# A change to a kernel

A Trainium2 kernel in raw Bass. Each change is traced through the code before it is run; then its result is given, and at the end why.

## The inputs

From the reference program:

~~~python
D_MODEL = 1024
BATCH = 1
SEQ = 512
DEPTH = 2
GRID_W = 64
CTX_LEN = 256
HEAD_DIM = 64
MIX_HALF = D_MODEL // 2
N_MOD = 9
D_FF = ((8 * D_MODEL // 3 + 127) // 128) * 128
EPS = 1e-6
ROPE_THETA = 10000.0
NEG = -1e30
N_EVEN = (DEPTH + 1) // 2
N_ODD = DEPTH // 2
A_HEADS = MIX_HALF // HEAD_DIM
A_KV_HEADS = A_HEADS // 4
WINDOW = 128
A_BLOCK = 128
A_W = A_HEADS * HEAD_DIM
A_KV = A_KV_HEADS * HEAD_DIM
B_GROUPS = MIX_HALF // HEAD_DIM
B_CHUNK = 128
B_W = B_GROUPS * HEAD_DIM
EVEN_SPLIT = [A_W, A_W + A_KV, A_W + 2 * A_KV, A_W + 2 * A_KV + B_W]
EVEN_IN = A_W + 2 * A_KV + 2 * B_W
EVEN_MIX = A_W + B_W
POOL_WINDOWS = (2, 4, 8, 16)
C_GROUPS = len(POOL_WINDOWS)
C_W = MIX_HALF
C_GROUP_W = C_W // C_GROUPS
D_HEADS = MIX_HALF // HEAD_DIM
D_W = D_HEADS * HEAD_DIM
NA_ROWS = 8
NA_COLS = 16
ODD_SPLIT = [C_W, C_W + D_W, C_W + 2 * D_W]
ODD_IN = C_W + 3 * D_W
ODD_MIX = C_W + D_W
DEPTH_2 = 1
HEAD_DIM_2 = 128
DN_HEADS = D_MODEL // 256
CONV_WIDTH = 4
CHUNK = 64
def setup_inputs(seed=0):
    out = dict(first_inputs(seed))
    for name, value in second_inputs(seed + 1).items():
        if name != "x":
            out[name + "_2"] = value
    return out
def setup_inputs(seed=0):
    import zlib
    import numpy as np
    out = dict(_drawn_inputs(seed))
    spreads = {}
    factors = {'ctx': 2.836,
     'a_q_gain': 8.0,
     'a_k_gain': 8.0,
     'a_sink': 8.0,
     'b_v_gain': 7.67,
     'b_bias': 3.44,
     'c_scale': 2.851,
     'd_q_gain': 8.0,
     'd_k_gain': 8.0,
     'd_rpb': 8.0,
     'norm_w_2': 5.685,
     'dn_dt_bias_2': 8.0,
     'dn_norm_w_2': 8.0,
     'q_norm_w_2': 8.0,
     'k_norm_w_2': 8.0}
    for name, (base, spread) in spreads.items():
        noise = np.random.default_rng([zlib.crc32(name.encode()), seed]).standard_normal(out[name].shape)
        drawn = base * np.exp(spread * noise) if base else spread * noise
        out[name] = jnp.asarray(drawn.astype(out[name].dtype))
    for name, factor in factors.items():
        out[name] = (out[name] * factor).astype(out[name].dtype)
    return out
~~~

## The kernel

This version passes the check below. Parts that the changes do not touch are left out, as marked.

~~~python
import concourse.bass as bass
from concourse import mybir
import numpy as np
from contextlib import ExitStack
P = 128
D = 1024
KD = D // P
TX, TC = 512, 256
T = TX + TC
DFF = 2816
NJ = DFF // P
JA = 11
JB = NJ - JA
EPS = 1e-6
NEG = -1e30
NMOD = 9
# ... lines 17 to 26 stand in the diff
        self.head = head
        self.loops = (tiles - 1 - head) // 4 if tiles >= 12 and loop else 0
def plan():
    stages = []
    for f in range(4):
        tok = T if f < 3 else TX
        ffn = [Stage(f"ffn{f}_up_a", 2 * JA, KD, tok, head=2), Stage(f"ffn{f}_down_a", KD, JA, tok),
               Stage(f"ffn{f}_up_b", 2 * JB, KD, tok), Stage(f"ffn{f}_down_b", KD, JB, tok)]
# ... lines 35 to 46 left out
        s.first = n
        n += s.tiles
    return stages
def build(nc, t):
    f32, f32r = mybir.dt.float32, mybir.dt.float32r
    ALU, ACT, AX = mybir.AluOpType, mybir.ActivationFunctionType, mybir.AxisListType
    STAGES = plan()
    ST = {s.name: s for s in STAGES}
# ... lines 55 to 57 left out
    with ctx:
# ... lines 59 to 63 left out
        def sb(name, at, shape, dt=f32):
            return nc.alloc_sbuf_tensor_at(name, [P] + list(shape), dt, offset=at)
        def words(*shape):
            return 4 * int(np.prod(shape))
        H_AT = region(words(KD, T))
        ZH_AT = region(words(KD, T))
        ZL_AT = region(words(KD, T))
        RAW_AT = region(words(4, WMAX))
        WH_AT = region(words(2, WMAX))
        WL_AT = region(words(2, WMAX))
        R_SIZE = 24 * words(T)
        R_AT = region(R_SIZE)
        SCR_AT = region(words(4, T))
        def small(name, shape, dt=f32):
            return sb(name, region(words(*shape)), shape, dt)
# ... lines 79 to 85 left out
        ident = small("ident", [P])
# ... lines 87 to 92 left out
        amul = small("amul", [2, 3, KD, 2])
        ngain = small("ngain", [2, 3, KD])
        eps_c = small("eps_c", [4])
        scc = small("scc", [KD, 2])
        csc = small("csc", [KD, 2])
        cols = small("cols", [64])
        pickT = small("pickT", [2, P])
        nmx = small("nmx", [4])
# ... lines 101 to 107 stand in the diff
        hidh = sb("hidh", R_AT, [JA, T], f32r)
        hidl = sb("hidl", R_AT + words(JA, T), [JA, T], f32r)
        adaw = sb("adaw", R_AT, [4, KD, 512])
        xin = sb("xin", ZH_AT, [6, D])
        adarow = sb("adarow", ZL_AT, [2, 512])
        adab = sb("adab", ZL_AT + words(2, 512), [2, NMOD * KD])
        ev = sb("ev", R_AT, [15, T])
# ... lines 115 to 135 left out
        pa = sb("pa", o3, [3, PADP])
        pcnt = sb("pcnt", SCR_AT, [4, TX])
        wpool = sb("wpool", o3 + words(3, PADP), [4, P])
        assert 3 * PADP + 4 * P <= 4 * T
        DW = TX + 4
        dn = sb("dn", R_AT, [12, DW])
        d2 = R_AT + words(12, DW)
# ... lines 143 to 151 stand in the diff
        assert d5 <= R_AT + R_SIZE, (d5 - R_AT)
        dmask = sb("dmask", SCR_AT, [9, P])
        wconv = sb("wconv", SCR_AT + words(9, P), [12, 4])
# ... lines 155 to 161 stand in the diff
        odnh = sb("odnh", R_AT, [4, TX], f32r)
        odnl = sb("odnl", R_AT + words(4, TX), [4, TX], f32r)
        dno = sb("dno", R_AT + words(8, DW), [4, TX])
        sw = R_AT + words(8, TX)
        sx = sb("sx", sw, [9, TX])
        s2 = sw + words(9, TX)
        svt = sb("svt", s2, [3, 4, P])
# ... lines 169 to 181 left out
        def S(name):
            if name not in made:
                made[name] = ctx.enter_context(nc.semaphore(name))
            return made[name]
        raw_loaded = [S(f"raw_loaded{c}") for c in range(4)]
        w_hi, w_lo, tile_done, drained = S("w_hi"), S("w_lo"), S("tile_done"), S("drained")
# ... lines 188 to 204 left out
        def load_tiles(sp, stage, src):
            b = stage.first
            w = stage.chunks * P
            def one(n, row):
                sp.wait_ge(w_lo, raw_free(n["v"]))
                sp.dma_start(raw[:, n["c"], 0:w], row).then_inc(raw_loaded[n["c"]], 16)
# ... lines 211 to 219 left out
        def run_tiles(eng, stage, one, done=0):
# ... lines 221 to 229 left out
        def split_hi(act, n, c, i):
            if i is None:
# ... lines 232 to 234 left out
                turn = n // 4
            else:
                w = STAGE_OF[c].chunks * P
                turn = i + c // 4
            act.wait_ge(raw_loaded[c % 4], turn * 16 + 16)
            act.wait_ge(tile_done, w_slot_free(n))
            nc.scalar.activation(wh[:, c % 2, 0:w], raw[:, c % 4, 0:w], ACT.Copy).then_inc(w_hi, 1)
        def split_lo(dve, n, c, i):
# ... lines 243 to 246 left out
            nc.vector.tensor_tensor(wl[:, c % 2, 0:w], raw[:, c % 4, 0:w], wh[:, c % 2, 0:w],
                                    ALU.subtract).then_inc(w_lo, 1)
        def products(pe, stage, xh, xl, chunk_ready=None):
# ... lines 250 to 265 left out
            if chunk_ready:
                pair = (stage.first, stage.first + 1)
# ... lines 268 to 299 left out
        def drain_residual(dve, stage, gate, norm=None):
            def use(n, k, c, i):
                dve.wait_ge(tile_done, sum_ready(n))
                for g, (s, e) in enumerate(segs(stage.tokens)):
                    a = psum[:, (c % 4) * 1024 + s:(c % 4) * 1024 + e]
                    col = gate(k, g)
# ... lines 306 to 329 left out
        def add_squares(dve, k, c, tokens):
# ... lines 331 to 334 left out
            else:
                dve.wait_ge(n_add, KD * k + c)
                nc.vector.tensor_tensor(s, s, scr[:, c % 2, 0:tokens], ALU.add).then_inc(n_add, 1)
# ... lines 338 to 343 left out
        def norm_act(act, k, tokens, scale, bias):
# ... lines 345 to 347 left out
            for c in range(KD):
# ... lines 349 to 354 left out
                nc.scalar.activation(zh[:, c, 0:tokens], scr[:, c % 2, 0:tokens], ACT.Copy).then_inc(n_hi, 1)
        def norm_dve(dve, k, tokens):
# ... lines 357 to 360 left out
            def scaled(c):
                nc.vector.tensor_tensor(scr[:, c % 2, 0:tokens], h[:, c, 0:tokens],
                                        root, ALU.mult).then_inc(n_t, 1)
            scaled(0)
            scaled(1)
            for c in range(KD):
                dve.wait_ge(n_hi, KD * k + c + 1)
                nc.vector.tensor_tensor(zl[:, c, 0:tokens], scr[:, c % 2, 0:tokens],
                                        zh[:, c, 0:tokens], ALU.subtract).then_inc(n_z, 1)
# ... lines 370 to 388 left out
        def ffn_pe(pe, f):
            k = NORM_OF_FFN[f]
            norm_pe(pe, k, ffn_parts(f)[0][0].tokens)
            for up, down, pairs in ffn_parts(f):
                products(pe, up, zh, zl, after_norm(pe, k) if pairs == f * NJ else None)
                pe.wait_ge(hid_done, pairs + up.tiles // 2)
                products(pe, down, hidh, hidl)
        def ffn_act(act, f):
            k, layer, s = NORM_OF_FFN[f], f // 2, 2 * (f % 2)
            tok = ffn_parts(f)[0][0].tokens
            split_hi(act, ST[f"ffn{f}_up_a"].first + 1, ST[f"ffn{f}_up_a"].first + 1, None)
            norm_act(act, k, tok, mulcol(layer, s), modcol(layer, 3 * s))
            for up, down, pairs in ffn_parts(f):
# ... lines 402 to 406 left out
                first = pairs == f * NJ
                act_tiles(act, up, silu, early=first)
                act_tiles(act, down, None if first else squares_of(act, k + 1, down))
        def ffn_dve(dve, f):
            k, layer, s = NORM_OF_FFN[f], f // 2, 2 * (f % 2)
            tok = ffn_parts(f)[0][0].tokens
            split_lo(dve, ST[f"ffn{f}_up_a"].first + 1, ST[f"ffn{f}_up_a"].first + 1, None)
            norm_dve(dve, k, tok)
            for up, down, pairs in ffn_parts(f):
                first = pairs == f * NJ
                def hidden(n, j, c, i):
# ... lines 418 to 420 left out
                    if i is None:
                        pair, jj = pairs + j // 2, j // 2
                        oh, ol = hidh[:, jj:jj + 1, 0:tok], hidl[:, jj:jj + 1, 0:tok]
                    else:
                        jj = i * 2 + (c - up.first) // 2
                        pair = i * 2 + (pairs + (c - up.first) // 2)
# ... lines 427 to 429 left out
                    dve.wait_ge(silu_done, pair + 1)
                    nc.vector.tensor_tensor(p, scr[:, b:b + 1, 0:tok],
                                            acc(c, tok).rearrange("p (a n) -> p a n", a=1),
                                            ALU.mult).then_inc(drained, 2)
                    dve.wait_ge(drained, n + 5)
                    nc.vector.tensor_copy(oh, p).then_inc(hid_hi, 1)
                    dve.wait_ge(hid_hi, pair + 1)
                    nc.vector.tensor_tensor(ol, p, oh, ALU.subtract).then_inc(hid_done, 1)
# ... lines 438 to 440 left out
        def bc(ap, shape):
            return ap.unsqueeze(2).to_broadcast(shape)
        def mid(ap, n):
            return ap.unsqueeze(1).to_broadcast([P, n, ap.shape[-1]])
        chain = {}
        def link(eng, name, ins):
            chain[name] = chain.get(name, 0) + 1
            ins.then_inc(S(name + "_chain"), 1)
            eng.wait_ge(S(name + "_chain"), chain[name])
# ... lines 450 to 546 left out
        class Item:
            def __init__(self, src, tokens, gain, rope):
                self.src, self.tokens, self.gain, self.rope = src, tokens, gain, rope
        class Group:
            def __init__(self, number, items, width, mean, sq, rr):
                self.number, self.items, self.width, self.mean, self.sq, self.rr = number, items, width, mean, sq, rr
                self.tokens = max(it.tokens for it in items)
# ... lines 554 to 665 left out
        for hd in range(4):
# ... lines 667 to 673 left out
        class Unit:
            def __init__(self, keys, segs, vals, out, scale, s, pt, c0=0, sink=None, before=None):
                self.keys, self.segs, self.vals, self.out, self.scale = keys, segs, vals, out, scale
                self.s, self.pt, self.c0, self.sink, self.before = s, pt, c0, sink, before
# ... lines 678 to 713 left out
        def att_act(act, name):
            us = units[name]
            for i in range(len(us) + 2):
# ... lines 717 to 732 left out
                if i >= 2 and len(us[i - 2].out) == 3:
# ... lines 734 to 736 left out
                    nc.scalar.activation(u.out[1], psum[r, O0 + u.u % 2 * 512:O0 + u.u % 2 * 512 + P],
                                         ACT.Copy).then_inc(at_hi, 1)
        def att_dve(dve, name, hi_before):
            us = units[name]
            for i in range(len(us) + 2):
                if i < len(us):
                    u = us[i]
                    w, k = len(u.vals) * P, u.u % 4
                    buf = u.s[:, u.u % 2, u.c0:u.c0 + w]
# ... lines 746 to 750 left out
                    for n, (c, cw, m) in enumerate(u.segs):
                        o = u.s[:, u.u % 2, c:c + cw]
                        if m is None:
                            ins = nc.vector.tensor_scalar(o, psum[:, c:c + cw], u.scale, None, ALU.mult)
                        else:
                            ins = nc.vector.scalar_tensor_tensor(o, psum[:, c:c + cw], u.scale, m,
# ... lines 757 to 759 left out
                    if u.sink is not None:
                        nc.vector.tensor_scalar(nmx[:, k:k + 1], nmx[:, k:k + 1], u.sink, -1.0,
                                                ALU.max, ALU.mult).then_inc(at_s, 1)
                    else:
                        nc.vector.tensor_scalar(nmx[:, k:k + 1], nmx[:, k:k + 1], -1.0, None,
                                                ALU.mult).then_inc(at_s, 1)
# ... lines 766 to 770 left out
                    nc.vector.tensor_scalar(buf, buf, rinv[:, k:k + 1], None, ALU.mult).then_inc(at_p, 1)
                if i >= 2:
# ... lines 773 to 775 left out
                    if len(u.out) == 3:
                        dve.wait_ge(at_hi, hi_before + i - 1)
                        nc.vector.tensor_tensor(u.out[2], a, u.out[1], ALU.subtract).then_inc(at_o, 1)
# ... lines 779 to 786 left out
        def even_pool(pool):
            pool.wait_ge(tile_done, sum_ready(EI.first - 1))
# ... lines 789 to 879 left out
        def even_dve(dve):
# ... lines 881 to 891 left out
            for a in range(6):
# ... lines 893 to 895 left out
                for g in range(2):
                    r = slice(64 * g, 64 * g + 64)
                    ins = nc.vector.tensor_tensor(b[r], mix[r, :, g, :], bbias[r], ALU.add)
                    link(dve, "dve", ins)
                nc.vector.tensor_tensor(b, b, ev[:, 7:11, a * P:(a + 1) * P], ALU.mult).then_inc(mx_d, 1)
                dve.wait_ge(mx_hi, a + 1)
                nc.vector.tensor_tensor(zl[:, 4:8, a * P:(a + 1) * P], b, zh[:, 4:8, a * P:(a + 1) * P],
                                        ALU.subtract).then_inc(cat_lo, 1)
# ... lines 904 to 912 left out
        def od_units():
            us = []
            for hd in range(8):
                r = slice(hd % 2 * 64, hd % 2 * 64 + 64)
                m = hd // 2
                for n in range(4):
# ... lines 919 to 921 left out
                    before = None
                    if n == 0:
                        def before(dve, hd=hd):
# ... lines 925 to 934 left out
        def odd_pool(pool):
            pool.wait_ge(n_z, KD * 5)
            pool.wait_ge(tile_done, sum_ready(OX.first - 1))
# ... lines 938 to 980 left out
        def odd_dve(dve):
# ... lines 982 to 987 left out
            def pool_group(n, g):
# ... lines 989 to 1003 left out
                nc.vector.tensor_tensor(ox[:, g, :], mean, ox[:, g, :], ALU.subtract).then_inc(pool_in, 1)
# ... lines 1005 to 1010 left out
            def pool_out(g):
                dve.wait_ge(pool_hi, g + 1)
                nc.vector.scalar_tensor_tensor(zl[:, g, 0:TX], psum[:, g * 512:g * 512 + TX],
                                               cols[:, CS + g:CS + g + 1], zh[:, g, 0:TX],
                                               ALU.mult, ALU.subtract).then_inc(pool_lo, 1)
# ... lines 1016 to 1019 left out
            drain_residual(dve, OO, lambda c, g: mod[:, 1, 5, c, g:g + 1], 5)
        DI, DZ = ST["dn_in"], ST["dn_z"]
        dn_loaded, conv_d, conv_s, ba_mm, ba_w, z_silu, gates_d, dn_fin, dn_hi, dn_lo = [S(x) for x in
            ("dn_loaded", "conv_done", "conv_silu", "ba_sum", "ba_split", "z_silu", "decay_done",
             "dn_gated", "dn_hi", "dn_lo")]
        s_zero = S("state_zero")
        BA0 = 1536
# ... lines 1027 to 1038 stand in the diff
            return bank(b).rearrange("p (h n) -> p h n", h=4)
        def dn_pool(pool):
            pool.wait_ge(n_z, KD * 7)
            pool.dma_start(dmask[:], t["c_dmask"]).then_inc(dn_loaded, 16)
# ... lines 1043 to 1210 stand in the diff
            products(pe, DZ, zh, zl)
            pe.wait_ge(drained, all_drained(DZ))
            pe.wait_ge(ba_w, 2)
            for a in range(4):
                s = slice(a * P, (a + 1) * P)
                for c in range(KD):
                    for j, (x, w) in enumerate(((zh, wbah), (zh, wbal), (zl, wbah))):
                        last = nc.tensor.matmul(psum[:, BA0 + a * NBA:BA0 + (a + 1) * NBA], x[:, c, s], w[:, c, :],
                                                start=(c == 0 and j == 0), stop=(c == KD - 1 and j == 2))
            last.then_inc(ba_mm, 1)
# ... lines 1221 to 1228 stand in the diff
        def dn_act(act):
            split_hi(act, DI.first + 1, DI.first + 1, None)
            norm_act(act, 6, TX, lambda c, g: cols[:, NW2 + c:NW2 + c + 1], lambda c, g: eps_c[:, 2:3])
            def conv_silu(m):
                act.wait_ge(conv_d, m + 1)
                nc.scalar.activation(dn[:, m, 4:DW], cacc[:, m % 2, :], ACT.Silu).then_inc(conv_s, 1)
            act_tiles(act, DI, lambda n, k, c, i: conv_silu(k - 1) if k else None, early=True)
            act.wait_ge(dn_loaded, 48)
            nc.scalar.activation(wbah[:], wba[:], ACT.Copy).then_inc(ba_w, 1)
# ... lines 1238 to 1241 left out
            heads_act(act, "dn_qk")
            act.wait_ge(ba_mm, 1)
            ba = psum[:, BA0:BA0 + 4 * NBA].rearrange("p (a n) -> p a n", a=4)
            row = lambda r: dncol[:, r, :].rearrange("p (a n) -> p a n", a=4)
            nc.scalar.activation(row(BETA), ba[:, :, 0:4], ACT.Sigmoid).then_inc(sp_s, 1)
            act.wait_ge(sp_d, 1)
# ... lines 1248 to 1255 stand in the diff
            nc.scalar.activation(odnh[:], dz[:], ACT.Copy).then_inc(dn_hi, 1)
        sp_s, sp_d = S("softplus_act"), S("softplus_dve")
        def dn_dve(dve):
            split_lo(dve, DI.first + 1, DI.first + 1, None)
            norm_dve(dve, 6, TX)
            dve.wait_ge(n_z, KD * 7)
            link(dve, "dve", nc.vector.memset(dn[:, :, 0:4], 0.0))
            def conv(n, m):
# ... lines 1264 to 1270 left out
                for j in range(1, 4):
                    ins = nc.vector.scalar_tensor_tensor(c, dn[:, m, 1 + j:1 + j + TX], wconv[:, m, j:j + 1], c,
# ... lines 1273 to 1275 left out
                ins.then_inc(conv_d, 1)
            drain_to(dve, DI, dn, lead=4, early=True, then=conv)
            drain_to(dve, DZ, dz)
            dve.wait_ge(ba_w, 1)
            nc.vector.tensor_tensor(wbal[:], wba[:], wbah[:], ALU.subtract).then_inc(ba_w, 1)
# ... lines 1281 to 1283 left out
            row = lambda r: dncol[:, r, :].rearrange("p (a n) -> p a n", a=4)
            dve.wait_ge(sp_s, 1)
            link(dve, "dve", nc.vector.tensor_tensor(row(SPX), ba[:, :, 4:8], mid(cols[:, DTB:DTB + 4], 4), ALU.add))
            link(dve, "dve", nc.vector.tensor_scalar(dncol[:, NAB, :], dncol[:, SPX, :], -1.0, None, ALU.mult))
            nc.vector.tensor_tensor(dncol[:, SPM, :], dncol[:, SPX, :], dncol[:, NAB, :], ALU.min).then_inc(sp_d, 1)
            link(dve, "dve", nc.vector.tensor_scalar(dncol[:, SPX, :], dncol[:, SPX, :], 0.0, -1.0, ALU.max, ALU.mult))
            dve.wait_ge(sp_s, 2)
            link(dve, "dve", nc.vector.tensor_tensor(dncol[:, SPX, :], dncol[:, SPX, :], dncol[:, SPE, :], ALU.subtract))
            nc.vector.memset(state[:, 0], 0.0).then_inc(s_zero, 1)
            ins = nc.vector.tensor_tensor(row(GG), row(SPX), mid(dncol[:, EAL, 0:4], 4), ALU.mult)
# ... lines 1294 to 1301 stand in the diff
            dve.wait_ge(z_silu, 1)
            nc.vector.tensor_tensor(dz[:], dz[:], dn[:, 0:4, 4:DW], ALU.mult).then_inc(dn_fin, 1)
            dve.wait_ge(dn_hi, 1)
            nc.vector.tensor_tensor(odnl[:], dz[:], odnh[:], ALU.subtract).then_inc(dn_lo, 1)
            dve.wait_ge(dn_lo, 1)
        SW = [ST[f"swa{hd}_in"] for hd in range(4)]
        sw_loaded, svt_tr, svt_cp = S("sw_loaded"), S("swv_transposed"), S("swv_copied")
        def sw_units(hd):
            us = []
            for n in range(4):
# ... lines 1312 to 1315 left out
                for j, (g, a) in enumerate(blocks):
                    if j and j % 4 and blocks[j - 1][0] == g:
                        q, k, c, w = keys.pop()
                        first = blocks[j - w // P][1]
# ... lines 1320 to 1331 left out
        for hd in range(4):
# ... lines 1333 to 1391 left out
        def tail_act(act):
# ... lines 1393 to 1396 left out
            nc.scalar.activation(osh[:], oswa[:], ACT.Copy).then_inc(os_hi, 1)
# ... lines 1398 to 1403 left out
            def upper(n, k, c, i):
                act.wait_ge(mg_d, k + 1)
                nc.scalar.activation(zh[:, k, 0:TX], gt[:, k, :], ACT.Copy).then_inc(mg_hi, 1)
            act_tiles(act, BS, upper)
            act_tiles(act, OU)
        def tail_dve(dve):
            drain_to(dve, SZ, szt)
            dve.wait_ge(sz_silu, 1)
            nc.vector.tensor_tensor(oswa[:], oswa[:], szt[:], ALU.mult).then_inc(sz_m, 1)
            dve.wait_ge(os_hi, 1)
            nc.vector.tensor_tensor(osl[:], oswa[:], osh[:], ALU.subtract).then_inc(os_lo, 1)
# ... lines 1415 to 1417 left out
            def gate_dn(n, k, c, i):
                dve.wait_ge(tile_done, sum_ready(n))
                nc.vector.tensor_tensor(gt[:, k, :], acc(c, TX), gt[:, k, :], ALU.mult).then_inc(drained, 1)
            dve_tiles(dve, BD, gate_dn)
            def gate_swa(n, k, c, i):
# ... lines 1423 to 1426 left out
                nc.vector.tensor_tensor(gt[:, k, :], gt[:, k, :], gt[:, 8 + k, :], ALU.add).then_inc(mg_d, 1)
# ... lines 1428 to 1516 left out
def shape_constants():
# ... lines 1518 to 1525 left out
        for first in heads:
# ... lines 1527 to 1533 left out
    tok = np.arange(TX)
    m = 16
    inv = (1.0 / (np.float32(10000.0) ** (np.arange(m, dtype=f) / f(m)))).astype(f)
    row, col = (tok // 64).astype(f), (tok % 64).astype(f)
# ... lines 1538 to 1552 left out
    sm = [neg(k >= q), neg(k <= q)]
# ... lines 1554 to 1564 left out
    for lv in range(6):
# ... lines 1566 to 1572 left out
def lay_out(inp):
# ... lines 1574 to 1582 left out
    up = np.stack([np.stack([tiles(g[:, :DFF], KD), tiles(g[:, DFF:], KD)], 1) for g in gu])
# ... lines 1584 to 1597 left out
    half, cq, dr, ck = np.ix_(np.arange(2), np.arange(64), np.arange(16), np.arange(64))
# ... lines 1599 to 1638 left out
~~~

## The check

Each version is built for the chip and then run in the instruction-level simulator with its race detector on. The run must end, and the outputs must be finite and agree with the reference within bounds. A version can fail by a data race, a semaphore race, a deadlock, NaN or inf, wrong values, a read of memory that it has not written, or a refusal by the build. The simulator fills memory that was never written with NaN and refuses most reads of bytes that still belong to an earlier tile. The race detector takes semaphore waits and drains, with what follows from them, as order. Queue order serves between TensorE's matmuls and transposes, except in the row-tile case below; on another engine it does not order a compute instruction's write after an earlier compute instruction's read, whatever the distance. It also counts as data races, when nothing orders them, two engines on one PSUM bank and 32-partition quadrant, reads included; two matmuls from different row tiles of one tiling mode into one bank and quadrant; and two Pool instructions in which different Q7 cores both read or both write the same 16 partitions, the cores being counted from each operand's start partition. A wait on an engine's compute instruction covers its earlier compute instructions. Most reads of SBUF or PSUM bytes last written under another tensor's name are refused, padding included.

## Change 1, to the kernel above

~~~diff
--- before.py
+++ after.py
@@ -17,10 +17,10 @@
 WMAX = max(JA, NJ - JA) * P
 NBA = 8
 class Steps:
-    def __init__(self, sem, names, before=0):
-        self.sem, self.names, self.before = sem, list(names), before
-    def at(self, turn, name):
-        return self.before + turn * len(self.names) + self.names.index(name) + 1
+    def __init__(self, sem, order):
+        self.sem, self.order = sem, list(order)
+    def at(self, tile, name):
+        return tile // 2 * len(self.order) + self.order.index((tile % 2, name)) + 1
 class Stage:
     def __init__(self, name, tiles, chunks, tokens, head=0, loop=True):
         self.name, self.tiles, self.chunks, self.tokens = name, tiles, chunks, tokens
@@ -101,7 +101,7 @@
         rsum = small("rsum", [4])
         esink = small("esink", [4])
         rinv = small("rinv", [4])
-        dncol = small("dncol", [12, 16])
+        dncol = small("dncol", [13, 16])
         psum = ctx.enter_context(nc.psum_tensor("psum", [P, 4096], f32))
         assert place["at"] <= nc.sbuf_usable_end, place["at"]
         AQ, AK, BV, DQ, DK, CS, NW2, DNW, QN, KN, SINK = 0, 1, 2, 6, 7, 8, 12, 20, 21, 24, 27
@@ -143,9 +143,9 @@
         dz = sb("dz", d2, [4, TX])
         d3 = d2 + words(4, TX)
         names = ["vb", "kbe", "ke", "et", "lt", "at_", "tt", "uu", "xx", "uc", "wt", "vn", "qe"]
-        dnb = {}
+        dnbs = [{}, {}]
         for i, n_ in enumerate(names):
-            dnb[n_] = sb("dn_" + n_, d3 + words(i, 512), [4, P])
+            dnbs[0][n_] = sb("dn0_" + n_, d3 + words(i, 512), [4, P])
         d4 = d3 + words(len(names), 512)
         state = sb("state", d4, [3, 4, P])
         d5 = d4 + words(3, 512)
@@ -155,7 +155,15 @@
         wba = sb("wba", SCR_AT + words(9, P) + words(48), [KD, NBA])
         wbah = sb("wbah", SCR_AT + words(9, P) + words(48 + 64), [KD, NBA], f32r)
         wbal = sb("wbal", SCR_AT + words(9, P) + words(48 + 128), [KD, NBA], f32r)
-        cacc = sb("cacc", SCR_AT + words(9, P) + words(48 + 192), [2, TX])
+        CACC_AT = SCR_AT + words(9, P) + words(48 + 192)
+        cacc = sb("cacc", CACC_AT, [2, TX])
+        busy = ST["swa0_in"].first % 2
+        rooms = [base + words(1 - busy, WMAX) + words(i, 512) for base in (WH_AT, WL_AT) for i in range(3)]
+        rooms += [base + words(busy, WMAX) + words(KD, P) for base in (WH_AT, WL_AT)]
+        rooms += [d5 + words(i, 512) for i in range(3)] + [CACC_AT + words(i, 512) for i in range(2)]
+        assert d5 + words(3, 512) <= R_AT + R_SIZE and len(rooms) == len(names)
+        for n_, at in zip(names, rooms):
+            dnbs[1][n_] = sb("dn1_" + n_, at, [4, P])
         assert 9 * P + 240 + 1024 <= 4 * T
         dsq = sb("dsq", d3, [2, TX])
         drr = sb("drr", d3 + words(2, TX), [2, TX])
@@ -1027,12 +1035,21 @@
         ALOG, DTB = 35, 39
         BETA, SPX, SPM, SPE, GG, EAL, NAB = 0, 1, 2, 3, 4, 5, 6
         SM = 7
-        pe_n = ["col", "row", "kk", "tm", "ut", "x1", "tu1", "x2", "tu2", "x3", "tu3", "x4", "tu4",
-                "x5", "tu5", "uw", "ws0", "up0", "ws1", "up1", "o"]
-        act_n = ["gc", "eg", "er", "et", "tt", "x1", "x2", "x3", "x4", "x5", "uw", "o"]
-        dve_n = ["gb", "dl", "be", "et", "el", "lt", "vb", "u1", "c1", "tu1", "c2", "tu2", "c3", "tu3",
-                 "c4", "tu4", "c5", "tu5", "v0", "s0", "v1", "s1"]
-        dp, da, dd = (Steps(S("dn_pe"), pe_n), Steps(S("dn_act"), act_n), Steps(S("dn_dve"), dve_n))
+        LV = range(1, 6)
+        pe_n = ([(s, x) for s in (0, 1) for x in ("col", "row", "kk", "tm")] + [(0, "ut"), (1, "ut")] +
+                [(s, f"{x}{lv}") for lv in LV for x in ("x", "tu") for s in (0, 1)] + [(0, "uw"), (1, "uw")] +
+                [(0, "ws0"), (0, "up0"), (0, "ws1"), (0, "up1"), (1, "ws0"), (0, "o"), (1, "up0"), (1, "ws1"),
+                 (1, "up1"), (1, "o")])
+        act_n = ([(s, x) for s in (0, 1) for x in ("gc", "eg", "er", "et")] + [(0, "tt"), (1, "tt")] +
+                 [(s, f"x{lv}") for lv in LV for s in (0, 1)] + [(s, x) for x in ("uw", "o") for s in (0, 1)])
+        dve_n = ([(0, "gb"), (1, "gb")] +
+                 [(s, x) for s in (0, 1) for x in ("dl", "be", "et", "el", "lt", "vb", "u1", "c1")] +
+                 [(s, x) for lv in LV for x in ([f"c{lv + 1}"] if lv < 5 else []) + [f"u{lv}+"] for s in (0, 1)] +
+                 [(s, x) for s in (0, 1) for x in ("v0", "s0", "v1", "s1")])
+        dve_n = [y for s, x in dve_n for y in
+                 ([(s, "tt" + x[1])] if x in ("u1+", "u2+", "u3+", "u4+") else []) +
+                 [(s, "tu" + x[1]) if x[-1] == "+" else (s, x)]]
+        dp, da, dd = Steps(S("dn_pe"), pe_n), Steps(S("dn_act"), act_n), Steps(S("dn_dve"), dve_n)
         def bank(b, n=512):
             return psum[:, b * 512:b * 512 + n]
         def bank4(b):
@@ -1043,168 +1060,224 @@
             pool.dma_start(wconv[:], t["wconv"]).then_inc(dn_loaded, 16)
             pool.dma_start(wba[:], t["wba"]).then_inc(dn_loaded, 16)
         MASKT, CUM, BLK = dmask[:, 0, :], dmask[:, 1, :], dmask[:, 2, :]
-        def dn_tile_pe(pe, a):
-            def w(steps, name, turn=a):
-                pe.wait_ge(steps.sem, steps.at(turn, name))
-            def done(ins):
-                ins.then_inc(dp.sem, 1)
+        def waiter(eng):
+            return lambda steps, name, a: eng.wait_ge(steps.sem, steps.at(a, name))
+        def dn_head_pe(pe, a):
+            w, buf = waiter(pe), dnbs[a % 2]
             tok = slice(4 + a * P, 4 + (a + 1) * P)
-            if a:
+            if a % 2:
+                w(da, "gc", a - 1)
+            elif a:
                 w(dd, "s1", a - 1)
                 w(da, "o", a - 1)
             g4 = dncol[:, GG, a * 4:a * 4 + 4]
             nc.tensor.matmul(psum[:, 0:4], CUM, g4, start=True, stop=True)
-            done(nc.tensor.matmul(psum[:, 4:8], BLK, g4, start=True, stop=True))
-            w(dd, "gb")
+            nc.tensor.matmul(psum[:, 4:8], BLK, g4, start=True, stop=True).then_inc(dp.sem, 1)
+            w(dd, "gb", a)
+            if a % 2:
+                w(dd, "lt", a - 1)
             for hd in range(4):
-                nc.tensor.matmul(bank4(1)[:, hd], dnb["xx"][:, hd], CUM, start=True, stop=True)
-                last = nc.tensor.matmul(bank4(2)[:, hd], dnb["uc"][:, hd], ident[:], start=True, stop=True)
-            done(last)
+                nc.tensor.matmul(bank4(1)[:, hd], buf["xx"][:, hd], CUM, start=True, stop=True)
+                last = nc.tensor.matmul(bank4(2)[:, hd], buf["uc"][:, hd], ident[:], start=True, stop=True)
+            last.then_inc(dp.sem, 1)
             for hd in range(4):
                 q, k = dn[:, hd, tok], dn[:, 4 + hd, tok]
                 nc.tensor.matmul(bank4(3)[:, hd], k, k, start=True, stop=True)
                 last = nc.tensor.matmul(bank4(4)[:, hd], k, q, start=True, stop=True)
-            done(last)
+            last.then_inc(dp.sem, 1)
+            if a % 2:
+                w(dd, "vb", a - 1)
             for hd in range(4):
                 nc.tensor.transpose(bank4(5)[:, hd], dn[:, 4 + hd, tok], ident[:])
                 last = nc.tensor.transpose(bank4(6)[:, hd], dn[:, 8 + hd, tok], ident[:])
-            done(last)
-            w(dd, "u1")
-            for hd in range(4):
-                last = nc.tensor.transpose(bank4(7)[:, hd], dnb["uu"][:, hd], ident[:])
-            done(last)
-            for lv in range(1, 6):
-                w(dd, f"c{lv}")
-                if lv == 1:
-                    w(da, "tt")
-                else:
-                    w(dd, f"tu{lv - 1}")
+            last.then_inc(dp.sem, 1)
+        def dn_invert_pe(pe, pair):
+            w = waiter(pe)
+            for a in pair:
+                w(dd, "u1", a)
                 for hd in range(4):
-                    last = nc.tensor.matmul(bank4(0)[:, hd], dnb["uc"][:, hd], dnb["tt"][:, hd],
+                    last = nc.tensor.transpose(bank4(7 - a % 2)[:, hd], dnbs[a % 2]["uu"][:, hd], ident[:])
+                last.then_inc(dp.sem, 1)
+            for lv in LV:
+                for a in pair:
+                    buf, b0 = dnbs[a % 2], 3 * (a % 2)
+                    w(dd, f"c{lv}", a)
+                    if lv == 1:
+                        w(da, "tt", a)
+                    else:
+                        w(dd, f"tt{lv - 1}", a)
+                    for hd in range(4):
+                        last = nc.tensor.matmul(bank4(b0)[:, hd], buf["uc"][:, hd], buf["tt"][:, hd],
+                                                start=True, stop=True)
+                    last.then_inc(dp.sem, 1)
+                for a in pair:
+                    buf, b0 = dnbs[a % 2], 3 * (a % 2)
+                    w(da, f"x{lv}", a)
+                    if lv > 1:
+                        w(dd, f"tu{lv - 1}", a)
+                    for hd in range(4):
+                        last = nc.tensor.matmul(bank4(b0 + 1)[:, hd], buf["xx"][:, hd], buf["uu"][:, hd],
+                                                start=True, stop=True)
+                    if lv < 5:
+                        for hd in range(4):
+                            last = nc.tensor.matmul(bank4(b0 + 2)[:, hd], buf["uu"][:, hd], buf["xx"][:, hd],
+                                                    start=True, stop=True)
+                    last.then_inc(dp.sem, 1)
+            for a in pair:
+                buf = dnbs[a % 2]
+                bu, bw = UW_BANKS[a % 2]
+                w(dd, "tu5", a)
+                for hd in range(4):
+                    nc.tensor.matmul(bank4(bu)[:, hd], buf["uu"][:, hd], buf["vb"][:, hd], start=True, stop=True)
+                    last = nc.tensor.matmul(bank4(bw)[:, hd], buf["kbe"][:, hd], buf["uu"][:, hd],
                                             start=True, stop=True)
-                done(last)
-                w(da, f"x{lv}")
-                for hd in range(4):
-                    last = nc.tensor.matmul(bank4(1)[:, hd], dnb["xx"][:, hd], dnb["uu"][:, hd],
-                                            start=True, stop=True)
-                if lv < 5:
-                    for hd in range(4):
-                        last = nc.tensor.matmul(bank4(2)[:, hd], dnb["uu"][:, hd], dnb["xx"][:, hd],
-                                                start=True, stop=True)
-                done(last)
-            w(dd, "tu5")
-            for hd in range(4):
-                nc.tensor.matmul(bank4(3)[:, hd], dnb["uu"][:, hd], dnb["vb"][:, hd], start=True, stop=True)
-                last = nc.tensor.matmul(bank4(4)[:, hd], dnb["kbe"][:, hd], dnb["uu"][:, hd],
-                                        start=True, stop=True)
-            done(last)
-            w(da, "uw")
-            for half in range(2):
-                st = state[:, (2 * a + half) % 3]
-                if a == 0 and half == 0:
+                last.then_inc(dp.sem, 1)
+        UW_BANKS = ((6, 7), (2, 5))
+        PAIRS = ((0, 1), (2, 3))
+        def dn_state_pe(pe, pair):
+            w = waiter(pe)
+            def new_values(a, half):
+                if a + half == 0:
                     pe.wait_ge(s_zero, 1)
                 elif half:
-                    w(dd, "s0")
+                    w(dd, "s0", a)
+                elif a % 2:
+                    w(dd, "s1", a - 1)
+                if half == 0:
+                    w(da, "uw", a)
+                st = state[:, (2 * a + half) % 3]
                 for hd in range(4):
-                    last = nc.tensor.matmul(bank4(5 + 2 * half)[:, hd], dnb["wt"][:, hd], st[:, hd],
+                    last = nc.tensor.matmul(bank4(3 * half)[:, hd], dnbs[a % 2]["wt"][:, hd], st[:, hd],
                                             start=True, stop=True)
-                done(last)
-                w(dd, f"v{half}")
+                last.then_inc(dp.sem, 1)
+            def update(a, half):
+                w(dd, f"v{half}", a)
                 r = slice(64 * half, 64 * half + 64)
                 for hd in range(4):
-                    last = nc.tensor.matmul(bank4((6 + 2 * half) % 8)[:, hd], dnb["ke"][r, hd], dnb["vn"][r, hd],
-                                            start=True, stop=True)
-                done(last)
-            for hd in range(4):
-                o = bank4(1)[:, hd]
-                nc.tensor.matmul(o, dnb["vn"][:, hd], dnb["at_"][:, hd], start=True, stop=False)
-                for half in range(2):
-                    c = slice(64 * half, 64 * half + 64)
-                    last = nc.tensor.matmul(o[:, c], state[:, (2 * a + half) % 3, hd], dnb["qe"][:, hd, c],
-                                            start=False, stop=half == 1)
-            done(last)
-        def dn_tile_act(act, a):
-            def w(steps, name, turn=a):
-                act.wait_ge(steps.sem, steps.at(turn, name))
+                    last = nc.tensor.matmul(bank4(1 + 3 * half)[:, hd], dnbs[a % 2]["ke"][r, hd],
+                                            dnbs[a % 2]["vn"][r, hd], start=True, stop=True)
+                last.then_inc(dp.sem, 1)
+            def output(a):
+                buf = dnbs[a % 2]
+                for hd in range(4):
+                    o = bank4(6 + a % 2)[:, hd]
+                    nc.tensor.matmul(o, buf["vn"][:, hd], buf["at_"][:, hd], start=True, stop=False)
+                    for half in range(2):
+                        c = slice(64 * half, 64 * half + 64)
+                        last = nc.tensor.matmul(o[:, c], state[:, (2 * a + half) % 3, hd], buf["qe"][:, hd, c],
+                                                start=False, stop=half == 1)
+                last.then_inc(dp.sem, 1)
+            a0, a1 = pair
+            new_values(a0, 0)
+            update(a0, 0)
+            new_values(a0, 1)
+            update(a0, 1)
+            new_values(a1, 0)
+            output(a0)
+            update(a1, 0)
+            new_values(a1, 1)
+            update(a1, 1)
+            output(a1)
+        def dn_pair_act(act, pair):
+            w = waiter(act)
             def run(out, in_, f=ACT.Copy, **kw):
                 nc.scalar.activation(out, in_, f, **kw).then_inc(da.sem, 1)
-            w(dp, "col")
-            run(dncol[:, SM, 0:8], psum[:, 0:8])
-            w(dd, "dl")
-            nc.scalar.activation(dncol[:, SM + 1, 0:4], dncol[:, SM, 0:4], ACT.Exp)
-            run(dncol[:, SM + 1, 4:8], dncol[:, SM, 8:12], ACT.Exp)
-            w(dp, "row")
-            if a:
-                w(dp, "ws1", a - 1)
-            run(dnb["wt"][:], bank4(1), ACT.Exp)
-            w(dd, "et")
-            run(dnb["et"][:], dnb["et"][:], ACT.Exp)
-            w(dp, "ut")
-            run(dnb["tt"][:], bank4(7))
-            for lv in range(1, 6):
-                w(dp, f"x{lv}")
-                run(dnb["xx"][:], bank4(0))
-            w(dp, "uw")
-            nc.scalar.activation(dnb["xx"][:], bank4(3), ACT.Copy)
-            run(dnb["wt"][:], bank4(4))
-            w(dp, "o")
-            run(dn[:, 0:4, 4 + a * P:4 + (a + 1) * P], bank4(1))
-        def dn_tile_dve(dve, a):
-            def w(steps, name, turn=a):
-                dve.wait_ge(steps.sem, steps.at(turn, name))
-            def done(ins, name):
+            for a in pair:
+                buf, sm = dnbs[a % 2], SM + 3 * (a % 2)
+                w(dp, "col", a)
+                run(dncol[:, sm, 0:8], psum[:, 0:8])
+                w(dd, "dl", a)
+                nc.scalar.activation(dncol[:, sm + 1, 0:4], dncol[:, sm, 0:4], ACT.Exp)
+                run(dncol[:, sm + 1, 4:8], dncol[:, sm, 8:12], ACT.Exp)
+                w(dp, "row", a)
+                if a >= 2:
+                    w(dp, "ws1", a - 2)
+                run(buf["wt"][:], bank4(1), ACT.Exp)
+                w(dd, "et", a)
+                run(buf["et"][:], buf["et"][:], ACT.Exp)
+            for a in pair:
+                w(dp, "ut", a)
+                run(dnbs[a % 2]["tt"][:], bank4(7 - a % 2))
+            for lv in LV:
+                for a in pair:
+                    w(dp, f"x{lv}", a)
+                    run(dnbs[a % 2]["xx"][:], bank4(3 * (a % 2)))
+            for a in pair:
+                bu, bw = UW_BANKS[a % 2]
+                w(dp, "uw", a)
+                nc.scalar.activation(dnbs[a % 2]["xx"][:], bank4(bu), ACT.Copy)
+                run(dnbs[a % 2]["wt"][:], bank4(bw))
+            for a in pair:
+                w(dp, "o", a)
+                run(dn[:, 0:4, 4 + a * P:4 + (a + 1) * P], bank4(6 + a % 2))
+        def dn_pair_dve(dve, pair):
+            w = waiter(dve)
+            tt = nc.vector.tensor_tensor
+            full = [P, 4, P]
+            def done(ins, name, a):
                 ins.then_inc(dd.sem, 1)
                 dve.wait_ge(dd.sem, dd.at(a, name))
-            tt = nc.vector.tensor_tensor
-            full = [P, 4, P]
-            tok = slice(4 + a * P, 4 + (a + 1) * P)
-            g4, b4 = dncol[:, GG, a * 4:a * 4 + 4], dncol[:, BETA, a * 4:a * 4 + 4]
-            if a:
-                w(dp, "o", a - 1)
-            nc.vector.tensor_copy(dnb["xx"][:], bc(g4, full))
-            done(nc.vector.tensor_copy(dnb["uc"][:], bc(b4, full)), "gb")
-            w(da, "gc")
-            done(tt(dncol[:, SM, 8:12], dncol[:, SM, 4:8], dncol[:, SM, 0:4], ALU.subtract), "dl")
-            w(da, "eg")
-            done(tt(dncol[:, SM + 1, 8:12], dncol[:, SM + 1, 0:4], b4, ALU.mult), "be")
-            w(dp, "row")
-            w(da, "er")
-            for hd in range(4):
-                last = nc.vector.scalar_tensor_tensor(dnb["et"][:, hd], bank4(1)[:, hd],
-                                                      dncol[:, SM, hd:hd + 1], MASKT, ALU.subtract, ALU.add)
-            done(last, "et")
-            nc.vector.tensor_copy(dncol[:, SM + 2, 0:8].rearrange("p (h s) -> p h s", h=4), dnb["wt"][:, :, 63:128:64])
-            done(tt(dnb["qe"][:], dn[:, 0:4, tok], dnb["wt"][:], ALU.mult), "el")
-            w(da, "et")
-            w(dp, "kk")
-            link(dve, "dve", tt(dnb["lt"][:], dnb["et"][:], bank4(2), ALU.mult))
-            tt(dnb["at_"][:], dnb["et"][:], bank4(4), ALU.mult)
-            done(tt(dnb["lt"][:], dnb["lt"][:], bank4(3), ALU.mult), "lt")
-            w(dp, "tm")
-            tt(dnb["vb"][:], bank4(6), bc(b4, full), ALU.mult)
-            tt(dnb["kbe"][:], bank4(5), bc(dncol[:, SM + 1, 8:12], full), ALU.mult)
-            done(tt(dnb["ke"][:], bank4(5), bc(dncol[:, SM + 1, 4:8], full), ALU.mult), "vb")
-            link(dve, "dve", tt(dnb["uc"][:], dnb["lt"][:], mid(dmask[:, 3, :], 4), ALU.mult))
-            done(tt(dnb["uu"][:], mid(ident[:, :], 4), dnb["uc"][:], ALU.subtract), "u1")
-            for lv in range(1, 6):
-                if lv > 1:
-                    w(dp, f"x{lv - 1}")
-                done(tt(dnb["uc"][:], dnb["lt"][:], mid(dmask[:, 3 + lv, :], 4), ALU.mult), f"c{lv}")
-                w(dp, f"tu{lv}")
+            for a in pair:
+                nc.vector.tensor_copy(dnbs[a % 2]["xx"][:], bc(dncol[:, GG, a * 4:a * 4 + 4], full))
+                nc.vector.tensor_copy(dnbs[a % 2]["uc"][:], bc(dncol[:, BETA, a * 4:a * 4 + 4], full))\
+                    .then_inc(dd.sem, 1)
+            for a in pair:
+                buf, sm = dnbs[a % 2], SM + 3 * (a % 2)
+                b4 = dncol[:, BETA, a * 4:a * 4 + 4]
+                tok = slice(4 + a * P, 4 + (a + 1) * P)
+                if a >= 2:
+                    w(dp, "o", a - 2)
+                w(da, "gc", a)
+                done(tt(dncol[:, sm, 8:12], dncol[:, sm, 4:8], dncol[:, sm, 0:4], ALU.subtract), "dl", a)
+                w(da, "eg", a)
+                done(tt(dncol[:, sm + 1, 8:12], dncol[:, sm + 1, 0:4], b4, ALU.mult), "be", a)
+                w(dp, "row", a)
+                w(da, "er", a)
+                for hd in range(4):
+                    last = nc.vector.scalar_tensor_tensor(buf["et"][:, hd], bank4(1)[:, hd],
+                                                          dncol[:, sm, hd:hd + 1], MASKT, ALU.subtract, ALU.add)
+                done(last, "et", a)
+                nc.vector.tensor_copy(dncol[:, sm + 2, 0:8].rearrange("p (h s) -> p h s", h=4),
+                                      buf["wt"][:, :, 63:128:64])
+                tt(buf["qe"][:], dn[:, 0:4, tok], buf["wt"][:], ALU.mult).then_inc(dd.sem, 1)
+                w(da, "et", a)
+                w(dp, "kk", a)
+                link(dve, "dve", tt(buf["lt"][:], buf["et"][:], bank4(2), ALU.mult))
+                tt(buf["at_"][:], buf["et"][:], bank4(4), ALU.mult)
+                done(tt(buf["lt"][:], buf["lt"][:], bank4(3), ALU.mult), "lt", a)
+                w(dp, "tm", a)
+                tt(buf["vb"][:], bank4(6), bc(b4, full), ALU.mult)
+                tt(buf["kbe"][:], bank4(5), bc(dncol[:, sm + 1, 8:12], full), ALU.mult)
+                tt(buf["ke"][:], bank4(5), bc(dncol[:, sm + 1, 4:8], full), ALU.mult).then_inc(dd.sem, 1)
+                link(dve, "dve", tt(buf["uc"][:], buf["lt"][:], mid(dmask[:, 3, :], 4), ALU.mult))
+                done(tt(buf["uu"][:], mid(ident[:, :], 4), buf["uc"][:], ALU.subtract), "u1", a)
+                tt(buf["uc"][:], buf["lt"][:], mid(dmask[:, 4, :], 4), ALU.mult).then_inc(dd.sem, 1)
+            for lv in LV:
                 if lv < 5:
-                    tt(dnb["tt"][:], dnb["tt"][:], bank4(2), ALU.subtract)
-                done(tt(dnb["uu"][:], dnb["uu"][:], bank4(1), ALU.subtract), f"tu{lv}")
-            for half in range(2):
-                r = slice(64 * half, 64 * half + 64)
-                s0, s1 = state[:, (2 * a + half) % 3], state[:, (2 * a + half + 1) % 3]
-                w(dp, f"ws{half}")
-                w(da, "uw")
-                done(tt(dnb["vn"][r], dnb["xx"][r], bank4(5 + 2 * half)[r], ALU.subtract), f"v{half}")
-                w(dp, "x5")
-                el = dncol[:, SM + 2, 0:8].rearrange("p (h s) -> p h s", h=4)[:, :, half]
-                link(dve, "dve", tt(dnb["uc"][:], s0, bc(el, full), ALU.mult))
-                w(dp, f"up{half}")
-                done(tt(s1, dnb["uc"][:], bank4((6 + 2 * half) % 8), ALU.add), f"s{half}")
+                    for a in pair:
+                        w(dp, f"x{lv}", a)
+                        tt(dnbs[a % 2]["uc"][:], dnbs[a % 2]["lt"][:], mid(dmask[:, 4 + lv, :], 4), ALU.mult)\
+                            .then_inc(dd.sem, 1)
+                for a in pair:
+                    buf, b0 = dnbs[a % 2], 3 * (a % 2)
+                    w(dp, f"tu{lv}", a)
+                    if lv > 1:
+                        w(dd, f"tu{lv - 1}", a)
+                    if lv < 5:
+                        tt(buf["tt"][:], buf["tt"][:], bank4(b0 + 2), ALU.subtract).then_inc(dd.sem, 1)
+                    tt(buf["uu"][:], buf["uu"][:], bank4(b0 + 1), ALU.subtract).then_inc(dd.sem, 1)
+            for a in pair:
+                buf, sm = dnbs[a % 2], SM + 3 * (a % 2)
+                for half in range(2):
+                    r = slice(64 * half, 64 * half + 64)
+                    s0, s1 = state[:, (2 * a + half) % 3], state[:, (2 * a + half + 1) % 3]
+                    w(da, "uw", a)
+                    w(dp, f"ws{half}", a)
+                    done(tt(buf["vn"][r], buf["xx"][r], bank4(3 * half)[r], ALU.subtract), f"v{half}", a)
+                    el = dncol[:, sm + 2, 0:8].rearrange("p (h s) -> p h s", h=4)[:, :, half]
+                    link(dve, "dve", tt(buf["uc"][:], s0, bc(el, full), ALU.mult))
+                    w(dp, f"up{half}", a)
+                    done(tt(s1, buf["uc"][:], bank4(1 + 3 * half), ALU.add), f"s{half}", a)
         def dn_pe(pe):
             norm_pe(pe, 6, TX)
             products(pe, DI, zh, zl, after_norm(pe, 6))
@@ -1221,8 +1294,11 @@
             heads_pe(pe, "dn_qk")
             after_heads(pe, "dn_qk")
             pe.wait_ge(gates_d, 1)
-            for a in range(4):
-                dn_tile_pe(pe, a)
+            for pair in PAIRS:
+                for a in pair:
+                    dn_head_pe(pe, a)
+                dn_invert_pe(pe, pair)
+                dn_state_pe(pe, pair)
             pe.wait_ge(dd.sem, dd.at(3, "s1"))
             pe.wait_ge(da.sem, da.at(3, "o"))
             heads_pe(pe, "dn_o")
@@ -1248,8 +1324,8 @@
             link(act, "act", nc.scalar.activation(dncol[:, SPE, :], dncol[:, SPM, :], ACT.Exp))
             nc.scalar.activation(dncol[:, EAL, 0:4], cols[:, ALOG:ALOG + 4], ACT.Exp)
             nc.scalar.activation(dncol[:, SPE, :], dncol[:, SPE, :], ACT.Ln, bias=eps_c[:, 1:2]).then_inc(sp_s, 1)
-            for a in range(4):
-                dn_tile_act(act, a)
+            for pair in PAIRS:
+                dn_pair_act(act, pair)
             act.wait_ge(da.sem, da.at(3, "o"))
             heads_act(act, "dn_o")
             act.wait_ge(dn_fin, 1)
@@ -1294,8 +1370,8 @@
             ins.then_inc(gates_d, 1)
             dve.wait_ge(gates_d, 1)
             dve.wait_ge(s_zero, 1)
-            for a in range(4):
-                dn_tile_dve(dve, a)
+            for pair in PAIRS:
+                dn_pair_dve(dve, pair)
             dve.wait_ge(da.sem, da.at(3, "o"))
             heads_dve(dve, "dn_o")
             after_heads(dve, "dn_o")
~~~

### Trace

1. Hunks in order.
- `Steps`: counts per pair of tiles, with `at(tile, name)`.
- `dncol`: 12 to 13 rows.
- `dnb` becomes `dnbs[0]`, with the same places and new names `dn0_*`.
- `rooms`: places for the 13 tensors of `dnbs[1]` in WH, WL, past `d5`, and in `cacc`.
- Order lists `pe_n`, `act_n`, `dve_n`.
- `dn_head_pe`, `dn_invert_pe`, `dn_state_pe`: banks 0 to 7, semaphore `dn_pe`.
- `dn_pair_act` and `dn_pair_dve`: semaphores `dn_act`, `dn_dve`.
- Callers loop over `PAIRS`.

2. Do the order lists match the increments?
- PE: col, row, kk, tm for tile 0 then tile 1 (8); ut twice (2); five levels of x0, x1, tu0, tu1 (20); uw twice (2); ten state steps. That is 42. `dn_state_pe` issues ws0, up0, ws1, up1 of a0, ws0 of a1, o of a0, then up0, ws1, up1, o of a1, as listed.
- ACT: 8 + 2 + 10 + 2 + 2 = 24. The first instruction of the "eg" and "uw" pairs carries no increment, as the list needs.
- DVE: gb twice (2), then 8 names per tile (16). Levels 1 to 4 give c(lv+1) twice and tt, tu for each tile (24). tu5 twice (2) and v0, s0, v1, s1 per tile (8) make 52. The expansion of `u1+` gives `tt1`, `tu1`, while plain `u1` ends in "1" and stays. The code increments in that order.

Tile 2 therefore begins at base 42, 24 and 52. The counts close.

3. Can the waits form a cycle? For tile 1, PE waits `gc` of tile 0 before col, `lt` of tile 0 before row, and `vb` of tile 0 before tm. ACT and DVE finish the head of tile 0 using only col, row, kk, tm of tile 0, which PE has already issued. In the inversion, x(lv) needs c(lv) and tt(lv-1), while c(lv+1) needs x(lv) and tu(lv) needs ACT's x(lv). Each points backwards. ws0 of tile 1 waits `s1` of tile 0, which needs up1 of tile 0, issued earlier. No cycle.

4. PSUM banks.
- Row of tile 1 rewrites banks 1 and 2 after `lt` of tile 0. DVE reached that after waiting ACT's `er`, so both readers of bank 1 are done.
- `ut` of tile 1 writes bank 6 after `u1` of tile 1, a completed wait past `vb`.
- Level banks are 0, 1, 2 for the even tile and 3, 4, 5 for the odd one. The odd tile's x1 writes bank 3 after `c1` of tile 1, past `lt`.
- UW uses 6, 7 and 2, 5. Bank 6 was last read by ACT's `tt` of tile 1, awaited at x1; banks 2 and 5 were read at `tt4`, awaited at x5.
- ws0 of tile 1 rewrites bank 0 after `s1` of tile 0.
- Outputs use 6 and 7, which ACT read at uw; PE waited `uw` of tile 0 for 6 and 7.

Closed.

5. `dncol` rows: SM = 7, so sm is 7 or 10, reaching row 12; 13 rows suffice.

6. Do the new places fit? `WMAX = max(JA, NJ - JA) * P`, with NJ = 2816/128 = 22 and JA = 11, so WMAX = 11 × 128 = 1408 words. A [4, P] tensor is 512 words. `words(i, 512) for i in range(3)` takes 3 × 512 = 1536 words in one slot of 1408, 128 words over. `words(KD, P)` starts at 1024 in the busy slot and ends at 1536, also 128 over. The only assert checks `d5` and the length of `rooms`, so nothing stops this at that place. Allocation is by explicit offset and tensors overlap freely elsewhere (`hidh` and `adaw` both at R_AT).

7. Which names collide? Zipping names with rooms gives: vb, kbe, ke in the free WH slot; et, lt, at_ in the free WL slot; tt at the busy WH slot plus 1024; uu at the busy WL slot plus 1024; xx, uc, wt past d5; vn, qe in cacc.

The parity of `ST["swa0_in"].first` rests partly on stages left out, so both cases are followed.

8. Case busy = 0. This is the likelier parity, as the printed stage sizes (22, 8, 22, 8 for each ffn; 2×JA) are even. Word offsets in WH are vb 1408 to 1920, kbe 1920 to 2432, ke 2432 to 2944, tt 1024 to 1536. Then tt's head 3 (1408 to 1536) is vb's head 0.

For tile 1 the sequence is:
- `tt(buf["vb"][:], bank4(6), bc(b4, full), ALU.mult)` writes vb.
- DVE reaches `u1`, PE does `ut`, and ACT runs `run(dnbs[a % 2]["tt"][:], bank4(7 - a % 2))` over vb's head 0.
- DVE rewrites tt at levels 1 to 4.
- At uw, PE reads `buf["vb"][:, hd]` with hd = 0.

Are those writes ordered? ACT waits `ut`, which followed `u1`, whose wait covers vb, so this is no race. It is a certain overwrite: vb's head 0 was last written under `dn1_tt`. The check refuses such a read.

9. Other overlaps in that case:
- uu overlaps et's head 0. et is last read for lt and at_, and `u1` comes after the `lt` wait, so that one is harmless.
- ke's head 3 falls at WH word 2816, past the end of `wh`, and at_'s head 3 past the end of `wl`. The following regions are WL and R by the order of the `region` calls; its padding is left out.
- If at_ reaches R, it covers `dn[:, 0, 0:128]`. ACT's `o` of tile 0 writes columns 4 to 131 there while PE's output of tile 1 reads at_, with no wait on that `o`. That would be a race, but later than the vb read.

10. Case busy = 1. ke covers WH words 1024 to 1536, that is words 0 to 127 of slot 1, the busy slot. By the choice of `busy`, that slot holds the first weights of `swa0_in`. The explicit `split_hi(act, DI.first + 1, ...)` at the start of `dn_act` suggests that each stage's first tile is split by the stage before, and nothing shown splits it again. Its products would read `wh` bytes written under `dn1_ke`. uu would also pass the end of WL by 128 words. If R follows without padding, `u1` of tile 3 overwrites the tile 0 output in `dn` row 0 before `dn_o` reads it. Both are again reads of bytes under another name.

11. Remaining reuse. xx and uc of tile 2 are rewritten after DVE's awaited `s1` of tile 1, past every PE read. qe and vn of tile 2 wait `o` of tile 0. wt of tile 2 waits `ws1` of tile 0. Operands are SBUF or PSUM on PE, ACT and DVE, none on GpSimd, and each DVE instruction has at most one PSUM tensor input, as the Trainium skill's PSUM page requires. These close.

12. Weighing. Order, counts and banks hold. The room arithmetic does not: 1536 words are placed in slots of 1408. With even parity the first consequence is PE's uw read of vb head 0 in tile 1, after `dn1_tt` took the bytes, on every schedule. With odd parity the expected refusal comes later. The possible race on `dn` comes after the first. The forecast is a read of another tensor's bytes; wrong values would follow if that were not refused.

Verdict before the run: it reads memory that it has not written, or goes out of bounds (chance of passing: 4 in 100).

### Result

The version read memory that it had not written, or went out of bounds.

~~~text
RuntimeError: Attempt to read data for sbuf tensor dn_99 (id: 56) accessed memory that's potentially conflicting with
  - dn1_uu_128 (line 65, 
~~~

## Trying a fix

Step 10, the busy = 1 case, found this: `dn1_uu` occupies WL words 2432 to 2943 of 2816, so 128 words reach the named `dn`. The same 1536-in-1408 sum sends `ke` and `at_` into prefetched weights. Four tensors need other room: the context columns of `h`, likely idle here.

~~~diff
--- before.py
+++ after.py
@@ -159,9 +159,13 @@
         cacc = sb("cacc", CACC_AT, [2, TX])
         busy = ST["swa0_in"].first % 2
-        rooms = [base + words(1 - busy, WMAX) + words(i, 512) for base in (WH_AT, WL_AT) for i in range(3)]
-        rooms += [base + words(busy, WMAX) + words(KD, P) for base in (WH_AT, WL_AT)]
+        in_h = ["vb", "kbe", "ke", "at_"]
+        for i, n_ in enumerate(in_h):
+            dnbs[1][n_] = h[:, i // 2 * 4:i // 2 * 4 + 4, TX + i % 2 * P:TX + (i % 2 + 1) * P]
+        own = [n_ for n_ in names if n_ not in in_h]
+        assert words(2, 512) <= words(WMAX) and 2 * P <= T - TX
+        rooms = [base + words(1 - busy, WMAX) + words(i, 512) for base in (WH_AT, WL_AT) for i in range(2)]
         rooms += [d5 + words(i, 512) for i in range(3)] + [CACC_AT + words(i, 512) for i in range(2)]
-        assert d5 + words(3, 512) <= R_AT + R_SIZE and len(rooms) == len(names)
-        for n_, at in zip(names, rooms):
+        assert d5 + words(3, 512) <= R_AT + R_SIZE and len(rooms) == len(own)
+        for n_, at in zip(own, rooms):
             dnbs[1][n_] = sb("dn1_" + n_, at, [4, P])
         assert 9 * P + 240 + 1024 <= 4 * T
~~~

Each free weight slot now holds two tensors, 1024 of 1408 words; three past `d5` and two in `cacc` make nine. The four views of `h` use columns 512 to 767, while the printed second-model stages use 0 to 511. DVE alone writes these four, and each rewrite follows the awaited output of the earlier tile. No space is added. The risks are the left-out definition of `h`, a left-out reader of its context columns, and a later fault hidden until now. Chance of passing: 77 in 100.

The patched version passed the check.

The run confirms that `h` can be sliced this way and that nothing else in the check needed its context columns; both were guesses at left-out lines. The patch cures the overrun: no buffer passes its slot, and no order is added. The two sets and the paired tiles stay; the context columns of `h` are no longer spare. That prefetched weights were hit rests on left-out lines. The patched version was not run on a chip.

## Why change 1 failed

The rule is the checker's: most reads of bytes last written under another name are refused. Before the change the tile loop had one buffer set, laid from `d3` inside R, and the assert on `d5` bounded it; no printed line placed a tile-loop buffer in WH or WL. By the code a chip would be harmed: if no padding stands between WL and R, head 0's outputs for 124 tokens would be inverse-matrix values (not run).

The trace in hindsight. Steps 6 and 10 decided it, with "If R follows without padding, `u1` of tile 3 overwrites the tile 0 output in `dn` row 0 before `dn_o` reads it". Step 8 is false in "This is the likelier parity": the message fits busy = 1. Its `vb` and `tt` overlap therefore does not arise, nor does step 9's possible race. Step 12 led with that branch. The result settles the parity and that WL meets R without enough padding to save `dn`. Step 10's guess that `ke` spoils the first `swa0_in` weights rests on left-out lines and was not reached; the patched version places no buffer in the busy slots. The counts 42, 24 and 52 recount correctly.

To carry over. When a change packs buffers into spare parts of reused regions at explicit offsets, compare each buffer's end with the end of its slot and name the neighbour past it, for both parities if the slot is chosen by one.
